# A change to a kernel

A Trainium2 kernel in Tile. Each change is traced through the code before it is run; then its result is given, and at the end why.

## The inputs

From the reference program:

~~~python
D_MODEL = 2048
BATCH = 1
SEQ = 256
DEPTH = 2
N_MIXERS = 4
HEAD_DIM = 128
GROUP_WIDTH = D_MODEL // N_MIXERS
MIX_WIDTH = N_MIXERS * GROUP_WIDTH
N_HEADS = GROUP_WIDTH // HEAD_DIM
Q_BLOCK = 128
ROPE_THETA = 10000.0
RMS_EPS = 1e-6
NEG_INF = -1e30
CMP_LEN = 32
CMP_STRIDE = 16
CMP_HIDDEN = HEAD_DIM
SEL_LEN = 64
SEL_TOPN = 16
WINDOW = 512
FORCED_BONUS = 1e6
MLA_Q_RANK = 384
MLA_KV_RANK = 128
MLA_NOPE = 128
MLA_ROPE = 64
MLA_V = 128
IN_WIDTH = sum(width for _, width in IN_SPLITS)
kernel_name = "hybrid_sb_nsa_fox_mla_layer"
_drawn_inputs = setup_inputs
def setup_inputs(seed: int = 0) -> dict:
    key = jax.random.key(seed)
    ks = jax.random.split(key, 17)
    f32 = jnp.float32
    def normal(k, shape, scale):
        return jax.random.normal(k, shape, f32) * scale
    def gain(k, shape):
        return 1.0 + 0.02 * jax.random.normal(k, shape, f32)
    flat = CMP_LEN * HEAD_DIM
    return {
        "x": normal(ks[0], (BATCH, SEQ, D_MODEL), 1.0),
        "pre_norm_g": gain(ks[1], (DEPTH, D_MODEL)),
        "post_norm_g": gain(ks[2], (DEPTH, D_MODEL)),
        "w_in": normal(ks[3], (DEPTH, D_MODEL, IN_WIDTH), D_MODEL ** -0.5),
        "b_in": normal(ks[4], (DEPTH, IN_WIDTH), 0.02),
        "w_out": normal(ks[5], (DEPTH, MIX_WIDTH, D_MODEL), MIX_WIDTH ** -0.5),
        "fox_forget_bias": jax.random.uniform(ks[6], (DEPTH, N_HEADS), f32, 1.0, 4.0),
        "nsa_cmp_pos_k": normal(ks[7], (DEPTH, CMP_LEN, HEAD_DIM), 0.02),
        "nsa_cmp_w1_k": normal(ks[8], (DEPTH, flat, CMP_HIDDEN), flat ** -0.5),
        "nsa_cmp_w2_k": normal(ks[9], (DEPTH, CMP_HIDDEN, HEAD_DIM), CMP_HIDDEN ** -0.5),
        "nsa_cmp_pos_v": normal(ks[10], (DEPTH, CMP_LEN, HEAD_DIM), 0.02),
        "nsa_cmp_w1_v": normal(ks[11], (DEPTH, flat, CMP_HIDDEN), flat ** -0.5),
        "nsa_cmp_w2_v": normal(ks[12], (DEPTH, CMP_HIDDEN, HEAD_DIM), CMP_HIDDEN ** -0.5),
        "mla_q_norm_g": gain(ks[13], (DEPTH, MLA_Q_RANK)),
        "mla_w_uq": normal(ks[14], (DEPTH, MLA_Q_RANK, N_HEADS * (MLA_NOPE + MLA_ROPE)), MLA_Q_RANK ** -0.5),
        "mla_kv_norm_g": gain(ks[15], (DEPTH, MLA_KV_RANK)),
        "mla_w_ukv": normal(ks[16], (DEPTH, MLA_KV_RANK, N_HEADS * (MLA_NOPE + MLA_V)), MLA_KV_RANK ** -0.5),
    }
def setup_inputs(seed=0):
    import zlib
    import numpy as np
    out = dict(_drawn_inputs(seed))
    spreads = {}
    factors = {'nsa_cmp_pos_k': 64.0, 'nsa_cmp_pos_v': 20.152, 'mla_q_norm_g': 8.0, 'mla_kv_norm_g': 8.0}
    for name, (base, spread) in spreads.items():
        noise = np.random.default_rng([zlib.crc32(name.encode()), seed]).standard_normal(out[name].shape)
        drawn = base * np.exp(spread * noise) if base else spread * noise
        out[name] = jnp.asarray(drawn.astype(out[name].dtype))
    for name, factor in factors.items():
        out[name] = (out[name] * factor).astype(out[name].dtype)
    return out
~~~

## The kernel

This version passes the check below. Parts that the changes do not touch are left out, as marked.

~~~python
from collections import deque
import numpy as np
import concourse.bass as bass
import concourse.bacc as bacc
import concourse.tile as tile
from concourse import mybir
# ... lines 7 to 12 stand in the diff
PSUM = bass.MemoryType.PSUM
D = 2048
S = 256
P = 128
L = 2
H = 4
# ... lines 19 to 21 left out
NEG = -1e30
SCALE = 128.0 ** -0.5
SCALE_MLA = 192.0 ** -0.5
SB_Q, SB_K, SB_V, SB_G = 0, 512, 1024, 1536
NSA_Q, NSA_KC, NSA_KW, NSA_G = 2048, 2560, 3072, 3340
FOX_Q, FOX_K, FOX_V, FOX_F, FOX_G = 3852, 4364, 4876, 5388, 5392
MLA_C, MLA_KR, MLA_G = 5904, 6416, 6480
CST = {}
def _layout():
# ... lines 31 to 37 stand in the diff
NCST = _layout()
def _constants():
    f = np.float32
    c = np.zeros((P, NCST), f)
    def put(name, v):
        a, b = CST[name]
        c[:, a:b] = np.asarray(v, f).reshape(P, b - a)
# ... lines 45 to 59 left out
    diag = np.where(i[None, :] <= i[:, None], 0.0, NEG)
    put("mask", np.concatenate([diag, np.zeros((P, P)), diag], 1))
    q = np.arange(S).reshape(2, P)
    n = np.arange(32)
    ok = (n[None, None, :] < 15) & (n[None, None, :] * 16 + 31 <= q[:, :, None])
    put("cadd", np.where(ok, 0.0, NEG).transpose(1, 0, 2))
    put("cmul", ok.astype(f).transpose(1, 0, 2))
    put("ntri", np.where(i[:, None] >= i[None, :], -1.0, 0.0))
# ... lines 68 to 85 stand in the diff
        self.kr, self.eng, self.key, self.base, self.per = kr, eng, key, base, per
    def __getattr__(self, name):
        f = getattr(self.eng, name)
# ... lines 89 to 97 left out
class Done:
    def __init__(self, kr):
        self.kr, self.t = kr, {}
    def add(self, key):
# ... lines 102 to 106 left out
        self.kr, self.eng = kr, eng
        self.issued = self.moved = 0.0
    def dma_start(self, out, src):
        n = 4
        for d in out.shape:
            n *= d
        self.issued = max(self.issued + 460, self.kr.dep)
        self.moved = max(self.moved, self.issued + 700) + n / 355
        self.came = self.moved + 900
        self.eng.dma_start(out, src)
# ... lines 117 to 122 left out
class Stream:
    RAW, BUFS = 3, 8
    def __init__(self, kr):
        self.kr = kr
# ... lines 127 to 130 left out
        self.parts = {}
# ... lines 132 to 136 left out
        kr = self.kr
# ... lines 138 to 156 left out
        kr = self.kr
        p, kk = divmod(self.his, 2)
# ... lines 159 to 169 left out
    def lo(self):
        kr = self.kr
        p, kk = divmod(self.los, 2)
        raw, w = self.raw[p]
        hi, lo = self.parts[p]
# ... lines 175 to 181 left out
    def tick(self, n=1):
        top = 2 * min(self.freed + self.BUFS - self.spare, len(self.specs))
        for _ in range(n):
            late = self.los - 2 * self.used < 4
# ... lines 186 to 198 left out
        self.kr.pt = max(self.kr.pt, self.end[2 * p], self.end[2 * p + 1] - 600)
        self.used += 1
        return self.parts[p]
    def free(self, n=1):
        for _ in range(n):
            del self.parts[self.freed]
            self.freed += 1
class Kernel:
    def __init__(self, nc, tc, a, pools):
        self.nc, self.tc, self.a = Engines(self, nc), tc, a
        self.__dict__.update(pools)
# ... lines 210 to 219 stand in the diff
        self.step()
        self.ws.tick()
    def now(self, at=0.0):
        self.dep = max(self.pt, at)
    def count(self, key, ns):
        self.clk[key] = max(self.clk[key], self.dep) + ns
        self.dep = self.clk[key] + 60
    def behind(self, key):
        return self.clk[key] - self.pt
    def step(self):
# ... lines 230 to 236 stand in the diff
                try:
                    ns = next(task[1])
                    task[0] = max(self.pt + ns, self.dep + 100)
                    if task[2]:
                        task[0] = self.pt
# ... lines 242 to 244 left out
                return True
        return False
    def spawn(self, gen, urgent=False):
# ... lines 248 to 261 stand in the diff
            yield 0
        task[2] = False
    def finish(self, key=None):
        n = 0
        while self.tasks if key is None else not self.done.at(key) <= self.pt:
            if not self.step():
                self.ws.tick()
                self.pt += 100
            n += 1
            assert n < 5000, key
    def pe(self, ns):
        self.pt += ns
        self.dep = max(self.dep, self.pt)
    def later(self, loads, key):
        def run(f, last):
            self.now()
            f()
            if last:
                self.done.t[key] = self.nc.sync.came
        for i, f in enumerate(loads):
            self.ws.side.append(lambda f=f, last=(i == len(loads) - 1): run(f, last))
    def consts(self):
        nc = self.nc
        self.ident = self.one.tile([P, P], F32, name="ident")
        nc.vector.memset(self.ident, 1.0)
        nc.gpsimd.affine_select(self.ident, self.ident, pattern=[[1, P]], compare_op=OP.is_equal, fill=0.0,
# ... lines 288 to 298 stand in the diff
        a, b = CST[name]
        return self.cst[:, a:b]
    def c3(self, name, n):
        return self.c(name).rearrange("p (t c) -> p t c", t=n)
    def bcast(self, src1d):
        t = self.bc.tile([P, 512], F32, name="bct")
        off = 0
        for s in src1d if isinstance(src1d, list) else [src1d]:
            w = s.shape[-1]
            self.nc.sync.dma_start(t[:, off:off + w],
# ... lines 309 to 320 stand in the diff
        if tag == "sp":
            t = self.ps.tile([P, 512], F32, name="sp", bufs=2)
        else:
            t = self.ps.tile([P, 512], F32, name="op", bufs=2)
        return t
# ... lines 326 to 337 left out
    def split(self, hi, lo, src):
        self.nc.scalar.activation(hi, src, AF.Copy)
        self.nc.vector.tensor_sub(lo, src, hi.bitcast(F32))
    def sigmoid(self, e, x):
        nc = self.nc
        nc.scalar.activation(e, x, AF.Exp, scale=-1.0)
        nc.scalar.activation(e, e, AF.Ln, bias=1.0)
        nc.scalar.activation(e, e, AF.Exp, scale=-1.0)
# ... lines 346 to 362 left out
    def turning(self, l, t, xt, new=None, after=None, came=None):
        nc = self.nc
        def steps(task):
# ... lines 366 to 369 left out
            for i in range(4):
# ... lines 371 to 386 left out
                for k in range(4):
                    kk = i * 4 + k
                    h = self.hcat[kk // 2][:, kk % 2, :]
                    hl.append((h[:, t * P:(t + 1) * P], h[:, S + t * P:S + (t + 1) * P]))
                    nc.scalar.activation(hl[k][0], ps[:, k * P:(k + 1) * P], AF.Copy, scale=g[:, kk:kk + 1])
                for k in range(4):
                    kk = i * 4 + k
                    nc.vector.scalar_tensor_tensor(hl[k][1], ps[:, k * P:(k + 1) * P], g[:, kk:kk + 1],
                                                   hl[k][0].bitcast(F32), op0=OP.mult, op1=OP.subtract)
# ... lines 396 to 402 stand in the diff
        if after is not None:
            after()
        ss = self.sm.tile([P, 4], F32, name="ni_ss")
        for i in range(4):
            junk = self.t512("junk")
            nc.scalar.activation(junk, self.part(xt, i), AF.Square, accum_out=ss[:, i:i + 1])
            yield 0
        if t == 0:
            self.rc_next = self.zp.tile([P, 2], F32, name="rc", bufs=2)
            self.rr_next = self.zp.tile([P, S], F32, name="rr", bufs=2)
        r = self.rc_next[:, t:t + 1]
        self.rsqrt(r, ss[:, 3:4], D, self.part_sums(ss))
        yield 0
        rep = self.t256("rep")[:, :P]
        nc.vector.tensor_copy(rep, r.to_broadcast([P, P]))
        yield 0
        yield from self.take(task, "op")
        tp = self.bank("op")
        nc.tensor.transpose(tp[:, :P], rep, self.ident)
        self.pe(107)
        nc.vector.tensor_copy(self.rr_next[:, t * P:(t + 1) * P], tp[:, :P])
        self.give("op")
        self.done.add(("r", l, t))
# ... lines 426 to 441 left out
    def accs(self, n):
        r = []
        for _ in range(n):
            m = self.mm.tile([P, 512], F32, name="mm")
            r.append(m)
        return r
    def chunk(self, blocks, evac):
# ... lines 449 to 454 stand in the diff
                    self.mm_t(row[0], hi, lo, b[1], ks)
                    if last:
                        evac(i, 0, row[0])
                else:
                    for t in range(2):
                        self.mm_k(row[t][:, :b[2]], self.h_at(ks, t), hi, lo, b[1], b[2], ks == 0, last)
# ... lines 461 to 466 stand in the diff
        acc = self.accs(2)
        dst = self.slot("kgrp").rearrange("p (t c) -> p t c", t=2)
        held = []
        def run(ks, t):
            self.finish(("h", l, t, ks // 2))
# ... lines 472 to 484 left out
        bias = self.k_bias(l, cols)
# ... lines 486 to 492 left out
        self.spawn(out, urgent=True)
# ... lines 494 to 502 left out
        for kk in range(2):
# ... lines 504 to 511 left out
        for kk in range(2):
# ... lines 513 to 524 left out
    def t_group(self, l, bias0, scale=None, gate=None, need=()):
        nc = self.nc
        dst = self.slot("tgrp")
        def evac(i, _, acc):
            d = dst[:, i * S:(i + 1) * S]
            u = self.evac_t(d, acc)
            def rest(task):
                for key in need:
                    yield from self.until(task, key)
                nc.vector.tensor_mul(d, u, self.rr)
                if gate is None:
                    yield 0
                    nc.scalar.activation(d, d, AF.Identity, bias=self.cols[:, bias0 + i:bias0 + i + 1],
                                         scale=1.0 if scale is None else scale)
                self.done.add((l, bias0, i))
            self.spawn(rest, urgent=True)
        self.chunk([("T", i * P) for i in range(4)], evac)
        if gate is not None:
            def silu(task):
                for hp in range(2):
                    sl = slice(hp * 512, (hp + 1) * 512)
                    for hh in range(2):
                        yield from self.until(task, (l, bias0, hp * 2 + hh))
                    e = self.t512("sig")
                    for hh in range(2):
                        c = bias0 + hp * 2 + hh
                        nc.scalar.activation(e[:, hh * S:(hh + 1) * S], dst[:, hp * 512 + hh * S:hp * 512 + (hh + 1) * S],
                                             AF.Exp, bias=self.ncols[:, c:c + 1], scale=-1.0)
                    nc.scalar.activation(e, e, AF.Ln, bias=1.0)
                    nc.scalar.activation(e, e, AF.Exp, scale=-1.0)
                    yield 0
                    for hh in range(2):
                        c = bias0 + hp * 2 + hh
                        d = dst[:, hp * 512 + hh * S:hp * 512 + (hh + 1) * S]
                        nc.vector.scalar_tensor_tensor(d, d, self.cols[:, c:c + 1], e[:, hh * S:(hh + 1) * S],
                                                       op0=OP.add, op1=OP.mult)
                    self.gate[gate, hp] = dst[:, sl]
                    self.done.add((l, "gate", gate, hp))
            self.spawn(silu)
# ... lines 564 to 574 stand in the diff
    def rope(self, dst, x, co, si, n, d):
        nc = self.nc
        half = d // 2
        tmp = self.t512("ropet")
        tmp = tmp[:, :n * d].rearrange("p (n d) -> p n d", n=n)
        nc.gpsimd.tensor_mul(tmp[:, :, :half], x[:, :, half:],
                             si[:, None, :half].to_broadcast([P, n, half]))
        nc.gpsimd.tensor_mul(tmp[:, :, half:], x[:, :, :half],
# ... lines 583 to 624 stand in the diff
        nc.tensor.matmul(o, v0, pt[:, :256], start=start, stop=False, skip_group_check=True)
        nc.tensor.matmul(o[:, 128:256], v1, pt[:, 256:384], start=False, stop=stop, skip_group_check=True)
        self.pe(650)
    def mix(self, l, g, hp, o):
        nc = self.nc
        m = self.t512("mixt")
        nc.vector.tensor_mul(m, o, self.gate[g, hp])
        m3 = m.rearrange("p (k c) -> p k c", k=2)
        if g not in self.mxh:
            self.mxh[g] = self.big.tile([P, 4, S], F32R, name="mxh", tag="big")
# ... lines 635 to 665 stand in the diff
            self.ci[name] = r
            r += n
        for name, v in (("posk", a["nsa_cmp_pos_k"][l]), ("posv", a["nsa_cmp_pos_v"][l])):
            loads.append(lambda r=r, v=v: nc.sync.dma_start(rows[r:r + 32, :], v))
            self.ci[name] = r
            r += 32
        ci = self.ci
        ci["sbg"], ci["foxqk"] = ci["sbqk"] + 12, ci["nsag"] + 4
        assert r <= 124
        self.later(loads, (l, "rows"))
        def turn(task):
# ... lines 677 to 680 left out
            self.cols_of[l] = self.zp.tile([P, P], F32, name="cols", bufs=2)
            nc.vector.tensor_copy(self.cols_of[l], tp[:, :P])
            nc.vector.tensor_scalar(self.cols_of[l][:, 124:128], self.cols_of[l][:, 0:4], SCALE, None, op0=OP.mult)
            self.ncols_of[l] = self.zp.tile([P, P], F32, name="ncols", bufs=2)
# ... lines 685 to 688 left out
    def mla(self, l, cq):
        nc = self.nc
        m = self.m = {}
        def pre(task):
# ... lines 693 to 702 left out
            for t in range(2):
# ... lines 704 to 706 left out
                for i, (a, b) in enumerate(((0, 384), (384, 512))):
                    nc.scalar.activation(junk[:, a:b], cq[:, t, a:b], AF.Square, scale=(b - a) ** -0.5,
                                         accum_out=ss[:, i:i + 1])
# ... lines 710 to 765 left out
            for t in range(2):
                o = self.bank("op")
# ... lines 768 to 770 left out
                nc.scalar.activation(v[:, t, :], o, AF.Copy)
                yield 0
# ... lines 773 to 784 stand in the diff
                  self.c3("cosr", 2)[:, t, :], self.c3("sinr", 2)[:, t, :], 4, 64)
        self.m["q3", t] = q3
    def mla_rope(self, l, nb):
        nc = self.nc
        m = self.m
        def rope(task):
            krs = []
            yield from self.until(task, "cst")
# ... lines 793 to 809 left out
                nc.vector.tensor_copy(m["qrT"][:, :, t * P:(t + 1) * P],
                                      tp[:, :256].rearrange("p (i c) -> p i c", i=2))
                nc.vector.tensor_copy(m["krT"][:, t * P:(t + 1) * P], tp[:, 256:384])
# ... lines 813 to 816 left out
    def nsa_kv(self, l):
        nc = self.nc
        b = self.bcast(self.a["b_in"][l, NSA_KC + 256:NSA_KC + 512])
        ci = self.ci["cmp"]
        sn = self.big.tile([P, 4, S], F32, name="sn", tag="big")
        self.sel, self.nkT = sn[:, 0:2, :], sn[:, 2:4, :]
# ... lines 823 to 843 left out
        def compress(task):
            yield from self.until(task, (l, "mla"))
            for i, (w1, w2) in enumerate((("nsa_cmp_w1_k", "nsa_cmp_w2_k"), ("nsa_cmp_w1_v", "nsa_cmp_w2_v"))):
# ... lines 847 to 861 left out
                for q in range(4):
                    yield from self.until(task, (l, "w1", i, q))
                    for j in range(8):
                        g = 32 * (j % 4)
                        nc.tensor.matmul(hp[g:g + 32, :P], blks[i][:, q * 8 + j, :], ws[q][:, j * P:(j + 1) * P],
                                         start=(q == 0 and j < 4), stop=(q == 3 and j >= 4),
                                         tile_position=(0, g), skip_group_check=True)
# ... lines 869 to 875 left out
                nc.tensor.matmul(h2[:, :P], hs, self.c("rep"), start=True, stop=True)
# ... lines 877 to 885 left out
                if i == 0:
# ... lines 887 to 891 left out
                    tp = self.bank("op")
                    nc.tensor.transpose(tp[:, :P], k1, self.ident)
                    nc.vector.tensor_copy(c, tp[:, :P])
                    self.kcT = c
                else:
                    nc.vector.tensor_copy(c, o[:, :P])
                    self.vc = c
                self.give("op")
# ... lines 900 to 911 stand in the diff
                self.rope(qq, q[:, t, :].rearrange("p (h d) -> p h d", h=4), self.c3("cos", 2)[:, t, :],
                          self.c3("sin", 2)[:, t, :], 4, P)
                qs.append(qq)
                yield 0
                yield from self.take(task, "sp")
                tp = self.bank("sp")
                for h in range(4):
                    nc.tensor.transpose(tp[:, h * P:(h + 1) * P], qq[:, h, :], self.ident)
                self.pe(430)
                nc.scalar.activation(q4[:, :, t * P:(t + 1) * P], tp.rearrange("p (h c) -> p h c", h=4),
                                     AF.Copy)
                self.give("sp")
            yield 0
            self.done.add((l, "nsa_q"))
        self.spawn(turn)
    def nsa_keys(self, l, nb):
        nc = self.nc
        br = self.sm.tile([P, 2, 12], F32, name="br")
        nc.scalar.activation(br, nb[:, :, 256:268], AF.Exp, scale=-1.0)
        nc.vector.tensor_scalar(br, br, 1.0, None, op0=OP.add)
        nc.vector.reciprocal(br, br)
        self.br = br.rearrange("p t (h b) -> p t h b", b=3)
        kT = self.nkT
        def turn(task):
            for t in range(2):
                kk = self.t256("kk").rearrange("p (i d) -> p i d", i=2)
# ... lines 938 to 951 left out
    def nsa_cmp(self, l):
        nc = self.nc
        def probs(task):
# ... lines 955 to 958 left out
            cp = self.bank("sp")
# ... lines 960 to 970 left out
            mx = self.sm.tile([P, 8], F32, name="cmx")
# ... lines 972 to 974 left out
            su = self.sm.tile([P, 8], F32, name="csu")
# ... lines 976 to 984 left out
            for t in range(2):
                nc.tensor.transpose(cp[:, t * P:(t + 1) * P],
                                    pc[:, t * 4:(t + 1) * 4, :].rearrange("p h n -> p (h n)"), self.ident)
            self.pe(220)
            self.pcT = self.zp.tile([P, S], F32, name="pcT", bufs=1)
            nc.vector.tensor_copy(self.pcT, cp[:, :S])
            self.give("sp")
# ... lines 992 to 1023 stand in the diff
                             skip_group_check=True)
# ... lines 1025 to 1079 stand in the diff
            x = self.slot("x")
            for j in range(2):
                c = i * 1024 + j * 512
                self.nc.sync.dma_start(x[:, j * 512:(j + 1) * 512], src[t * P:(t + 1) * P, c:c + 512])
            xs.append(x)
        return xs
    def out_proj(self, l, xsrc, dst):
# ... lines 1087 to 1091 left out
        def run(acc, i, w, toks):
            g, hp = ORDER[i]
# ... lines 1094 to 1143 left out
        for i in range(first, 8):
            run(acc, i, held[i], (1,))
            self.ws.free()
        evac(acc, 3, 1, g)
        post(1, xs[1])
    def layer(self, l, xsrc, dst):
        self.mxh, self.mxl, self.gate = {}, {}, {}
# ... lines 1151 to 1180 stand in the diff
            self.finish()
_NAMES = ("x", "pre_norm_g", "post_norm_g", "w_in", "b_in", "w_out", "fox_forget_bias",
          "nsa_cmp_pos_k", "nsa_cmp_w1_k", "nsa_cmp_w2_k", "nsa_cmp_pos_v", "nsa_cmp_w1_v", "nsa_cmp_w2_v",
          "mla_q_norm_g", "mla_w_uq", "mla_kv_norm_g", "mla_w_ukv")
def body(nc, tc, a, out):
    pools = {}
    from contextlib import ExitStack
    with ExitStack() as st:
        for name, bufs in (("one", 1), ("raw", Stream.RAW), ("whi", Stream.BUFS), ("wlo", Stream.BUFS), ("big", 20), ("bc", 3),
                           ("zp", 2), ("sm", 2)):
# ... lines 1191 to 1195 left out
        kr = Kernel(nc, tc, a, pools)
        kr.ws = Stream(kr)
# ... lines 1198 to 1216 left out
        kr.ws.load()
        for c in range(2, 4):
            for t in range(2):
# ... lines 1220 to 1227 stand in the diff
        kr.layer(1, x1, out)
def kernel(x, pre_norm_g, post_norm_g, w_in, b_in, w_out, fox_forget_bias,
           nsa_cmp_pos_k, nsa_cmp_w1_k, nsa_cmp_w2_k, nsa_cmp_pos_v, nsa_cmp_w1_v, nsa_cmp_w2_v,
           mla_q_norm_g, mla_w_uq, mla_kv_norm_g, mla_w_ukv):
    given = (x, pre_norm_g, post_norm_g, w_in, b_in, w_out, fox_forget_bias,
# ... lines 1233 to 1244 left out
~~~

## The check

Each version is built for the chip and then run in the instruction-level simulator with its race detector on. The run must end, and the outputs must be finite and agree with the reference within bounds. A version can fail by a data race, a semaphore race, a deadlock, NaN or inf, wrong values, a read of memory that it has not written, or a refusal by the build. The simulator fills memory that was never written with NaN and refuses most reads of bytes that still belong to an earlier tile. Tile gives a tile its slot at its first write; tiles of one tag take their slots in the order in which the code first writes them, while other ready work may be reordered; a deadlock over slots is found when the kernel is built. The race detector takes semaphore waits and drains, with what follows from them, as order. Queue order serves between TensorE's matmuls and transposes, except in the row-tile case below; on another engine it does not order a compute instruction's write after an earlier compute instruction's read, whatever the distance. It also counts as data races, when nothing orders them, two engines on one PSUM bank and 32-partition quadrant, reads included; two matmuls from different row tiles of one tiling mode into one bank and quadrant; and two Pool instructions in which different Q7 cores both read or both write the same 16 partitions, the cores being counted from each operand's start partition. A wait on an engine's compute instruction covers its earlier compute instructions. Most reads of SBUF or PSUM bytes last written under another tensor's name are refused, padding included.

## Change 1, to the kernel above

~~~diff
--- before.py
+++ after.py
@@ -7,6 +7,7 @@
 from concourse.bass_utils import run_bass_kernel_spmd
 F32 = mybir.dt.float32
 F32R = mybir.dt.float32r
+BF16 = mybir.dt.bfloat16
 AF = mybir.ActivationFunctionType
 OP = mybir.AluOpType
 AX = mybir.AxisListType
@@ -31,7 +32,7 @@
     off = 0
     for name, w in (("cos", 256), ("sin", 256), ("cosr", 128), ("sinr", 128),
                     ("cosc", 128), ("sinc", 128), ("mask", 384), ("cadd", 64), ("cmul", 64),
-                    ("ntri", 128), ("nones", 128), ("rep", 128), ("tri1", 256), ("sel", 4)):
+                    ("rep", 128), ("tri1", 256), ("sel", 7), ("ntri", 128), ("nones", 128)):
         CST[name] = (off, off + w)
         off += w
     return off
@@ -68,18 +69,20 @@
     put("nones", -np.ones((P, P)))
     put("tri1", np.concatenate([(i[:, None] <= i[None, :]).astype(f), np.ones((P, P))], 1))
     put("rep", (i[:, None] % 32 == i[None, :] % 32).astype(f))
-    sel = np.zeros((P, 4))
+    sel = np.zeros((P, 7))
     for h in range(4):
-        sel[h, h] = 1.0
-        sel[32 + h, h] = 1.0
+        for p in range(3):
+            for r in (4 * p + h, 32 + 4 * p + h):
+                sel[r, h] = 1.0
+                sel[r, 4 + p] = 1.0
     put("sel", sel)
     return c
 ORDER = [("mla", 0), ("mla", 1), ("nsa", 0), ("nsa", 1), ("sb", 0), ("sb", 1), ("fox", 0), ("fox", 1)]
 ROW0 = {"sb": 0, "nsa": 4, "fox": 8, "mla": 12}
-CHUNKS = [[(MLA_C, 512)], [(MLA_G, 512)], [(NSA_KW, 268), (MLA_KR, 64), (FOX_F, 4)], [(NSA_KC, 512)],
-          [(NSA_Q, 512)], [(NSA_G, 512)], [(SB_Q, 512)], [(SB_K, 512)], [(SB_V, 512)], [(SB_G, 512)],
+CHUNKS = [[(MLA_C, 512)], [(NSA_Q, 512)], [(NSA_KW, 268), (MLA_KR, 64), (FOX_F, 4)], [(MLA_G, 512)],
+          [(NSA_KC, 512)], [(NSA_G, 512)], [(SB_Q, 512)], [(SB_K, 512)], [(SB_V, 512)], [(SB_G, 512)],
           [(FOX_Q, 512)], [(FOX_K, 512)], [(FOX_V, 512)], [(FOX_G, 512)]]
-LAG = 1500
+LAG = 1000
 MAJOR = 6
 class Timed:
     def __init__(self, kr, eng, key, base, per):
@@ -210,10 +213,12 @@
         self.pt = self.dep = 0.0
         self.clk = {"v": 0.0, "s": 0.0, "g": 0.0}
         self.tasks = []
+        self.negr = None
+        self.hold = False
         self.free = {"sp": 2, "op": 2}
         self.freed = []
         self.done = Done(self)
-        self.cols_of, self.ncols_of, self.ci = {}, {}, {}
+        self.cols_of, self.ncols_of, self.fb, self.ci = {}, {}, {}, {}
         self.hcat, self.turn = {}, {}
     def pump(self, ns):
         self.pt += ns
@@ -230,7 +235,7 @@
         for f in [f for f in self.freed if f[0] <= self.pt]:
             self.freed.remove(f)
             self.free[f[1]] += 1
-        slow = max(self.behind("v"), self.behind("s")) > LAG
+        slow = self.hold or max(self.behind("v"), self.behind("s")) > LAG
         for i, task in enumerate(self.tasks):
             if task[0] <= self.pt and not (slow and not task[3]):
                 self.now()
@@ -248,14 +253,14 @@
         task = [self.pt, None, False, urgent]
         task[1] = gen(task)
         self.tasks.append(task)
-    def take(self, task, tag):
-        while not self.free[tag]:
+    def take(self, task, tag, n=1):
+        while self.free[tag] < n:
             task[2] = True
             yield 0
         task[2] = False
-        self.free[tag] -= 1
-    def give(self, tag):
-        self.freed.append((self.dep + 100, tag))
+        self.free[tag] -= n
+    def give(self, tag, n=1):
+        self.freed += [(self.dep + 100, tag)] * n
     def until(self, task, key):
         while not self.done.at(key) <= self.pt:
             task[2] = True
@@ -288,11 +293,11 @@
                                 base=0, channel_multiplier=-1)
         self.mhalf = self.one.tile([P, 2], F32, name="mhalf")
         nc.gpsimd.memset(self.mhalf, -0.5)
-        self.cst = self.one.tile([P, NCST], F32, name="cst")
-        self.fcb = self.one.tile([64, S], F32, name="fcb")
-        nc.vector.memset(self.fcb, 1.0)
-        self.fca = self.one.tile([64, S], F32, name="fca")
-        nc.vector.memset(self.fca, 1.0)
+        self.cst = self.one.tile([P, NCST - 2 * P], F32, name="cst")
+        self.fcb = self.one.tile([64, S], BF16, name="fcb")
+        nc.gpsimd.memset(self.fcb, 1.0)
+        self.fca = self.one.tile([64, S], BF16, name="fca")
+        nc.gpsimd.memset(self.fca, 1.0)
         self.lfp = self.one.tile([P, 2, 64], F32, name="lfp")
         nc.vector.memset(self.lfp, 0.0)
     def c(self, name):
@@ -309,12 +314,12 @@
                                      bass.AP(tensor=s.tensor, offset=s.offset, ap=[[0, P], [1, w]]))
             off += w
         return t
-    def t512(self, name):
-        return self.zp.tile([P, 512], F32, name=name, tag="t512", bufs=4)
-    def t256(self, name):
-        return self.zp.tile([P, 256], F32, name=name, tag="t256", bufs=6)
+    def t512(self, name, dt=F32):
+        return self.zp.tile([P, 512], dt, name=name, tag="t512", bufs=6)
+    def t256(self, name, dt=F32):
+        return self.zp.tile([P, 256], dt, name=name, tag="t256", bufs=6)
     def t384(self, name):
-        return self.zp.tile([P, 384], F32, name=name, tag="t384", bufs=5)
+        return self.zp.tile([P, 384], F32, name=name, tag="t384", bufs=4)
     def slot(self, name):
         return self.big.tile([P, 1024], F32, name=name, tag="big")
     def bank(self, tag):
@@ -396,7 +401,7 @@
                 self.give("sp")
                 self.done.add(("h", l, t, i))
                 yield 0
-            self.spawn(lambda task: self.factor(task, l, t, xt, after), urgent=True)
+            self.spawn(lambda task: self.factor(task, l, t, xt, after))
         self.spawn(steps, urgent=True)
     def factor(self, task, l, t, xt, after):
         nc = self.nc
@@ -449,6 +454,7 @@
         acc = [self.accs(1 if b[0] == "T" else 2) for b in blocks]
         for ks in range(NK // 2):
             last = ks == NK // 2 - 1
+            self.hold = last
             hi, lo = self.ws.get()
             for i, (b, row) in enumerate(zip(blocks, acc)):
                 if b[0] == "T":
@@ -461,6 +467,7 @@
                         if last:
                             evac(i, t, row[t])
             self.ws.free()
+        self.hold = False
     def first_chunk(self, l, cols):
         w = sum(n for _, n in cols)
         major = MAJOR if l else 0
@@ -564,11 +571,13 @@
         return dst, [(l, bias0, i) for i in range(4)]
     def k_bias(self, l, cols):
         return self.bcast([self.a["b_in"][l, c0:c0 + n] for c0, n in cols])
-    def k_group(self, l, cols):
+    def k_group(self, l, cols, need=None):
         w = sum(n for _, n in cols)
         b = self.k_bias(l, cols)
         dst = self.slot("kgrp").rearrange("p (t c) -> p t c", t=2)
         def evac(i, t, acc):
+            if need is not None:
+                self.finish(need)
             self.k_out(dst[:, t, :w], acc[:, :w], t, b[:, :w])
         self.chunk([("K", 0, w)], evac)
         return dst
@@ -583,42 +592,54 @@
                              si[:, None, half:].to_broadcast([P, n, half]))
         nc.vector.tensor_mul(dst, x, co[:, None, :].to_broadcast([P, n, d]))
         nc.vector.tensor_add(dst, dst, tmp)
-    def attend(self, pairs, scale, o, v0, v1, start, stop, gate=None):
-        nc = self.nc
-        sp = self.bank("sp")
-        n = len(pairs)
-        for a, q0, s1 in ((0, 0, 128), (128, 128, 256)):
-            for i, (q, k) in enumerate(pairs):
-                nc.tensor.matmul(sp[:, a:a + s1], q[:, q0:q0 + P], k[:, :s1], start=(i == 0),
-                                 stop=(i == n - 1))
-        self.pe(650 * n)
-        z = self.t384("z")
-        mx = self.sm.tile([P, 2], F32, name="mx", bufs=4)
-        nm = self.sm.tile([P, 2], F32, name="nm", bufs=4)
-        su = self.sm.tile([P, 2], F32, name="su", bufs=4)
+    def attend(self, items, scale):
+        nc = self.nc
+        sps = [self.bank("sp") for _ in items]
+        n = len(items[0][0])
+        for i in range(n):
+            for a, q0, s1 in ((0, 0, 128), (128, 128, 256)):
+                for sp, (pairs, *_) in zip(sps, items):
+                    q, k = pairs[i]
+                    nc.tensor.matmul(sp[:, a:a + s1], q[:, q0:q0 + P], k[:, :s1], start=(i == 0 and a == 0),
+                                     stop=(i == n - 1), skip_group_check=True)
+                    self.pe(1.7 * s1 if q.dtype == F32 else 0.43 * s1)
+        zs, sums = [], []
         m = self.c("mask")
-        for i, (a, b) in enumerate(((0, 128), (128, 384))):
-            nc.vector.tensor_tensor_reduce(z[:, a:b], sp[:, a:b], m[:, a:b], 1.0, NEG, OP.add, OP.max,
-                                           mx[:, i:i + 1])
-        nc.vector.tensor_scalar(nm, mx, -scale, None, op0=OP.mult)
+        halves = ((0, 128), (128, 384))
+        for sp in sps:
+            z = self.t384("z")
+            mx = self.sm.tile([P, 2], F32, name="mx", bufs=4)
+            nm = self.sm.tile([P, 2], F32, name="nm", bufs=4)
+            su = self.sm.tile([P, 2], F32, name="su", bufs=4)
+            for i, (a, b) in enumerate(halves):
+                nc.vector.tensor_tensor_reduce(z[:, a:b], sp[:, a:b], m[:, a:b], 1.0, NEG, OP.add, OP.max,
+                                               mx[:, i:i + 1])
+            nc.vector.tensor_scalar(nm, mx, -scale, None, op0=OP.mult)
+            yield 0
+            for i, (a, b) in enumerate(halves):
+                nc.scalar.activation(z[:, a:b], z[:, a:b], AF.Exp, bias=nm[:, i:i + 1], scale=scale,
+                                     accum_out=su[:, i:i + 1])
+            zs.append(z)
+            sums.append(su)
         yield 0
-        for i, (a, b) in enumerate(((0, 128), (128, 384))):
-            nc.scalar.activation(z[:, a:b], z[:, a:b], AF.Exp, bias=nm[:, i:i + 1], scale=scale,
-                                 accum_out=su[:, i:i + 1])
+        for z, su, item in zip(zs, sums, items):
+            nc.vector.reciprocal(su, su)
+            if item[-1] is not None:
+                nc.vector.tensor_mul(su, su, item[-1])
+            for i, (a, b) in enumerate(halves):
+                nc.vector.tensor_scalar(z[:, a:b], z[:, a:b], su[:, i:i + 1], None, op0=OP.mult)
         yield 0
-        nc.vector.reciprocal(su, su)
-        if gate is not None:
-            nc.vector.tensor_mul(su, su, gate)
-        for i, (a, b) in enumerate(((0, 128), (128, 384))):
-            nc.vector.tensor_scalar(z[:, a:b], z[:, a:b], su[:, i:i + 1], None, op0=OP.mult)
+        pts = []
+        for sp, z in zip(sps, zs):
+            for i in range(3):
+                nc.tensor.transpose(sp[:, i * P:(i + 1) * P], z[:, i * P:(i + 1) * P], self.ident)
+            self.pe(330)
+            pt = self.t384("pt")
+            nc.scalar.activation(pt, sp[:, :384], AF.Copy)
+            pts.append(pt)
         yield 0
-        for i in range(3):
-            nc.tensor.transpose(sp[:, i * P:(i + 1) * P], z[:, i * P:(i + 1) * P], self.ident)
-        self.pe(330)
-        pt = self.t384("pt")
-        nc.scalar.activation(pt, sp[:, :384], AF.Copy)
-        yield 0
-        self.pv(o, v0, v1, pt, start, stop)
+        for pt, (_, o, v0, v1, start, stop, _) in zip(pts, items):
+            self.pv(o, v0, v1, pt, start, stop)
         yield 0
     def pv(self, o, v0, v1, pt, start=True, stop=True):
         nc = self.nc
@@ -635,31 +656,33 @@
             self.mxl[g] = self.big.tile([P, 4, S], F32R, name="mxl", tag="big")
         self.split(self.mxh[g][:, hp * 2:hp * 2 + 2, :], self.mxl[g][:, hp * 2:hp * 2 + 2, :], m3)
         self.done.add((l, "mix", g, hp))
-    def lanes(self, l, g, head, need=()):
+    def lanes(self, l, g, heads, need=(), banks=1):
         for hp in range(2):
             def lane(task, hp=hp):
                 for key in need:
                     yield from self.until(task, key)
                 yield from self.take(task, "op")
-                yield from self.take(task, "sp")
+                yield from self.take(task, "sp", banks)
                 o = self.bank("op")
-                for hh in range(2):
-                    yield from head(hp * 2 + hh, o[:, hh * S:(hh + 1) * S])
-                self.give("sp")
+                o = [o[:, hh * S:(hh + 1) * S] for hh in range(2)], o
+                yield from heads(hp, o[0])
+                self.give("sp", banks)
                 yield from self.until(task, (l, "gate", g, hp))
-                self.mix(l, g, hp, o)
+                self.mix(l, g, hp, o[1])
                 self.give("op")
             self.spawn(lane)
     def vectors(self, l):
         nc, a = self.nc, self.a
         rows = self.zp.tile([P, P], F32, name="rows", bufs=1)
+        fb = self.fb[l] = self.zp.tile([P, 4], F32, name="fb")
+        v = a["fox_forget_bias"][l]
         nc.gpsimd.memset(rows, 0.0)
         b = a["b_in"][l]
         lay = [("sbqk", b[0:2048]), ("cmp", b[NSA_KC:NSA_KC + 256]), ("nsag", b[NSA_G:NSA_G + 1536]),
                ("foxg", b[FOX_G:FOX_G + 512]), ("mlag", b[MLA_G:MLA_G + 512]),
                ("qng", a["mla_q_norm_g"][l]), ("kvng", a["mla_kv_norm_g"][l])]
         r = 0
-        loads = []
+        loads = [lambda v=v: nc.sync.dma_start(fb, bass.AP(tensor=v.tensor, offset=v.offset, ap=[[0, P], [1, H]]))]
         for name, v in lay:
             n = v.shape[-1] // P
             loads.append(lambda r=r, n=n, v=v: nc.sync.dma_start(rows[r:r + n, :], v.rearrange("(r c) -> r c", c=P)))
@@ -773,12 +796,17 @@
             self.give("op")
             self.done.add((l, "mla"))
         self.spawn(pre)
-        def head(h, o):
-            r0, hp = 64 * (h % 2), h // 2
-            return self.attend([(m["qn"][:, h * S:(h + 1) * S], m["kn"][:, h * S:(h + 1) * S]),
-                                (m["qrT"][r0:r0 + 64, hp, :], m["krT"][r0:r0 + 64, :])], SCALE_MLA, o,
-                               m["v"][:, 0, h * P:(h + 1) * P], m["v"][:, 1, h * P:(h + 1) * P], True, True)
-        self.mla_head = head
+        def heads(hp, o):
+            items = []
+            for hh in range(2):
+                h = 2 * hp + hh
+                r = slice(64 * hh, 64 * hh + 64)
+                items.append(([(m["qn"][:, h * S:(h + 1) * S], m["kn"][:, h * S:(h + 1) * S]),
+                               (m["qrT"][r, hp, :], m["krT"][r, :])], o[hh],
+                              m["v"][:, 0, h * P:(h + 1) * P], m["v"][:, 1, h * P:(h + 1) * P],
+                              hh == 0, True, None))
+            return self.attend(items, SCALE_MLA)
+        self.mla_heads = heads
     def rope_q(self, t, qr):
         q3 = self.t256("q3")
         self.rope(q3.rearrange("p (h d) -> p h d", h=4), qr.rearrange("p (h d) -> p h d", h=4),
@@ -900,12 +928,16 @@
                 yield 0
             self.done.add((l, "cmp"))
         self.spawn(compress)
-    def nsa_q(self, l):
-        nc = self.nc
-        q = self.k_group(l, [(NSA_Q, 512)])
+    def nsa_q(self, l, need):
+        nc = self.nc
+        q = self.k_group(l, [(NSA_Q, 512)], need)
         self.nqT = self.slot("nqT")
         q4 = self.nqT.rearrange("p (h c) -> p h c", h=4)
         def turn(task):
+            yield from self.until(task, "cst")
+            if self.negr is None:
+                self.negr = self.one.tile([P, 2 * P], F32R, name="negr")
+                nc.scalar.activation(self.negr, self.neg, AF.Copy)
             qs = []
             for t in range(2):
                 qq = self.t512("qq").rearrange("p (h d) -> p h d", h=4)
@@ -992,32 +1024,36 @@
             yield 0
             self.done.add((l, "nsa_c"))
         self.spawn(probs)
-    def nsa_head(self, nb):
-        def head(h, o):
-            q = self.nqT[:, h * S:(h + 1) * S]
-            self.nc.tensor.matmul(o, self.vc[32 * h:32 * h + 32, :], self.pcT[32 * h:32 * h + 32, :], start=True,
-                                  stop=False, skip_group_check=True, tile_position=(32 * h, 0))
-            self.pe(430)
-            yield from self.attend([(q, self.nkT[:, 0, :])], SCALE, o, self.sel[:, 0, P:], self.sel[:, 1, P:],
-                                   False, False, self.br[:, :, h, 1])
-            yield from self.attend([(q, self.nkT[:, 1, :])], SCALE, o, nb[:, 0, 128:256], nb[:, 1, 128:256],
-                                   False, True, self.br[:, :, h, 2])
-        return head
+    def nsa_heads(self, nb):
+        def heads(hp, o):
+            for hh in range(2):
+                h = 2 * hp + hh
+                r = slice(32 * h, 32 * h + 32)
+                self.nc.tensor.matmul(o[hh], self.vc[r, :], self.pcT[r, :], start=(hh == 0), stop=False,
+                                      skip_group_check=True, tile_position=(32 * h, 0))
+                self.pe(430)
+                q = self.nqT[:, h * S:(h + 1) * S]
+                yield from self.attend([([(q, self.nkT[:, 0, :])], o[hh], self.sel[:, 0, P:], self.sel[:, 1, P:],
+                                         False, False, self.br[:, :, h, 1])], SCALE)
+                yield from self.attend([([(q, self.nkT[:, 1, :])], o[hh], nb[:, 0, 128:256], nb[:, 1, 128:256],
+                                         False, True, self.br[:, :, h, 2])], SCALE)
+        return heads
     def fox_cum(self, l, nb):
         nc = self.nc
-        fb = self.bcast(self.a["fox_forget_bias"][l])
+        fb = self.fb[l]
         f = self.sm.tile([P, 2, 4], F32, name="ff")
-        nc.vector.tensor_add(f, nb[:, :, 332:336], fb[:, None, :4].to_broadcast([P, 2, 4]))
+        nc.vector.tensor_add(f, nb[:, :, 332:336], fb[:, None, :].to_broadcast([P, 2, 4]))
         e = self.sm.tile([P, 2, 4], F32, name="fe")
         nc.scalar.activation(e, f, AF.Abs)
         nc.scalar.activation(e, e, AF.Exp, scale=-1.0)
         nc.scalar.activation(e, e, AF.Ln, bias=1.0)
         nc.vector.scalar_tensor_tensor(e, f, 0.0, e, op0=OP.min, op1=OP.subtract)
         lfp = self.lfp
-        nc.vector.tensor_scalar(lfp[:, :, 0:4], e, -1.0 / SCALE, None, op0=OP.mult)
-        nc.vector.tensor_scalar(lfp[:, :, 32:36], e, 1.0 / SCALE, None, op0=OP.mult)
+        for p in range(3):
+            nc.vector.tensor_scalar(lfp[:, :, 4 * p:4 * p + 4], e, -1.0 / SCALE, None, op0=OP.mult)
+            nc.vector.tensor_scalar(lfp[:, :, 32 + 4 * p:36 + 4 * p], e, 1.0 / SCALE, None, op0=OP.mult)
         def cum(task):
-            yield 0
+            yield from self.until(task, "cst")
             yield from self.take(task, "op")
             cp = self.bank("op")
             nc.tensor.matmul(cp[:64, :256], lfp[:, 0, :], self.c("tri1"), start=True, stop=False,
@@ -1025,55 +1061,94 @@
             nc.tensor.matmul(cp[:64, 128:256], lfp[:, 1, :], self.c("tri1")[:, :128], start=False, stop=True,
                              skip_group_check=True)
             self.pe(650)
-            nc.vector.tensor_copy(self.fcb[0:32, :], cp[0:32, :256])
-            nc.vector.tensor_copy(self.fca[32:64, :], cp[32:64, :256])
-            self.give("op")
-            yield 0
+            a, _ = CST["sel"]
+            sel = [self.cst[0:64, a + 4 + p:a + 5 + p] for p in range(3)]
+            rem = self.t256("frem")[:64, :]
+            keep = self.t256("fkeep")[:64, :]
+            for p in range(3):
+                b = self.zp.tile([64, S], BF16, name="fpart", tag="fpart", bufs=3)
+                src = cp[:64, :256] if p == 0 else rem
+                nc.scalar.activation(b, src, AF.Copy)
+                if p == 0:
+                    nc.vector.tensor_scalar(keep, b, sel[0], None, op0=OP.mult)
+                else:
+                    nc.vector.scalar_tensor_tensor(keep, b, sel[p], keep, op0=OP.mult, op1=OP.add)
+                if p < 2:
+                    nc.vector.tensor_sub(rem, src, b)
+                if p == 0:
+                    self.give("op")
+                yield 0
+            nc.vector.tensor_copy(self.fcb[0:32, :], keep[0:32, :])
+            nc.vector.tensor_copy(self.fca[32:64, :], keep[32:64, :])
             self.done.add((l, "cum"))
         self.spawn(cum)
-    def fox_head(self, q, k, v):
-        def head(h, o):
-            fa = self.t256("fa")[:64, :]
+    def fox_heads(self, q, k, v):
+        def heads(hp, o):
             a, _ = CST["sel"]
-            self.nc.vector.tensor_scalar(fa, self.fca, self.cst[0:64, a + h:a + h + 1], None, op0=OP.mult)
+            for hh in range(2):
+                h = 2 * hp + hh
+                fa = self.zp.tile([64, S], BF16, name="fa", tag="fpart", bufs=3)
+                self.nc.vector.tensor_scalar(fa, self.fca, self.cst[0:64, a + h:a + h + 1], None, op0=OP.mult)
+                yield 0
+                yield from self.attend([([(q[:, h * S:(h + 1) * S], k[:, h * S:(h + 1) * S]), (fa, self.fcb)], o[hh],
+                                         v[:, 0, h * P:(h + 1) * P], v[:, 1, h * P:(h + 1) * P], hh == 0, True,
+                                         None)], SCALE)
+        return heads
+    def sb_heads(self, q, k, v):
+        nc = self.nc
+        def strict(x):
+            x = x.rearrange("p (h c) -> p h c", h=2)[:, :, :P]
+            nc.gpsimd.affine_select(x, x, pattern=[[0, 2], [1, P]], compare_op=OP.is_gt, fill=0.0, base=0,
+                                    channel_multiplier=-1)
+        def heads(hp, o):
+            za, zb = self.bank("sp"), self.bank("sp")[:, :256]
+            for hh in range(2):
+                h = 2 * hp + hh
+                kk, qq = k[:, h * S:(h + 1) * S], q[:, h * S:(h + 1) * S]
+                nc.tensor.matmul(za[:, hh * S:(hh + 1) * S], kk[:, :P], qq, start=(hh == 0), stop=False,
+                                 skip_group_check=True)
+                nc.tensor.matmul(zb[:, hh * P:(hh + 1) * P], kk[:, P:], qq[:, P:], start=(hh == 0), stop=False,
+                                 skip_group_check=True)
+                self.pe(650)
+            parts = []
+            for z, mk in ((za, self.t512), (zb, self.t256)):
+                e = mk("sbe")
+                nc.scalar.activation(e, z, AF.Abs)
+                nc.scalar.activation(e, e, AF.Exp, scale=-1.0)
+                nc.scalar.activation(e, e, AF.Ln, bias=1.0)
+                nc.vector.scalar_tensor_tensor(e, z, 0.0, e, op0=OP.max, op1=OP.add)
+                strict(e)
+                parts.append((e, mk))
+                yield 0
+            for i, (e, mk) in enumerate(parts):
+                hi, lo = mk("sbhi", F32R), mk("sblo", F32R)
+                self.split(hi, lo, e)
+                parts[i] = (hi, lo)
             yield 0
-            yield from self.attend([(q[:, h * S:(h + 1) * S], k[:, h * S:(h + 1) * S]), (fa, self.fcb)], SCALE,
-                                   o, v[:, 0, h * P:(h + 1) * P], v[:, 1, h * P:(h + 1) * P], True, True)
-        return head
-    def sb_head(self, q, k, v):
-        nc = self.nc
-        def strict(x):
-            for c0 in (0, 256):
-                nc.gpsimd.affine_select(x[:, c0:c0 + P], x[:, c0:c0 + P], pattern=[[1, P]],
-                                        compare_op=OP.is_gt, fill=0.0, base=0, channel_multiplier=-1)
-        def head(h, o):
-            kk, qq = k[:, h * S:(h + 1) * S], q[:, h * S:(h + 1) * S]
-            zp = self.bank("sp")
-            nc.tensor.matmul(zp[:, :256], kk[:, :P], qq, start=True, stop=False, skip_group_check=True)
-            nc.tensor.matmul(zp[:, 256:384], kk[:, P:], qq[:, P:], start=False, stop=False,
-                             skip_group_check=True)
-            self.pe(650)
-            e = self.t384("z")
-            nc.scalar.activation(e, zp[:, :384], AF.Abs)
-            nc.scalar.activation(e, e, AF.Exp, scale=-1.0)
-            nc.scalar.activation(e, e, AF.Ln, bias=1.0)
-            nc.vector.scalar_tensor_tensor(e, zp[:, :384], 0.0, e, op0=OP.max, op1=OP.add)
-            strict(e)
+            nt, no = self.negr[:, :P], self.negr[:, P:]
+            late = za.rearrange("p (h c) -> p h c", h=2)[:, :, P:]
+            for i in range(2):
+                ea, eb = parts[0][i], parts[1][i]
+                nc.tensor.matmul(za, nt, ea, start=False, stop=False, skip_group_check=True)
+                nc.tensor.matmul(late, no, eb.rearrange("p (h c) -> p h c", h=2), start=False, stop=(i == 1),
+                                 skip_group_check=True)
+                nc.tensor.matmul(zb, nt, eb, start=False, stop=(i == 1), skip_group_check=True)
+            self.pe(870)
+            wa, wb = self.t512("sbw"), self.t256("sbw")
+            nc.scalar.activation(wa, za, AF.Exp)
+            nc.scalar.activation(wb, zb, AF.Exp)
+            strict(wa)
+            strict(wb)
             yield 0
-            nt, no = self.c("ntri"), self.c("nones")
-            nc.tensor.matmul(zp[:, :256], nt, e[:, :256], start=False, stop=False, skip_group_check=True)
-            nc.tensor.matmul(zp[:, 128:256], no, e[:, 256:384], start=False, stop=False,
-                             skip_group_check=True)
-            nc.tensor.matmul(zp[:, 256:384], nt, e[:, 256:384], start=False, stop=True,
-                             skip_group_check=True)
-            self.pe(860)
-            w = self.t384("pt")
-            nc.scalar.activation(w, zp[:, :384], AF.Exp)
-            strict(w)
+            for hh in range(2):
+                h = 2 * hp + hh
+                nc.tensor.matmul(o[hh], v[:, 0, h * P:(h + 1) * P], wa[:, hh * S:(hh + 1) * S], start=(hh == 0),
+                                 stop=False, skip_group_check=True)
+                nc.tensor.matmul(o[hh][:, P:], v[:, 1, h * P:(h + 1) * P], wb[:, hh * P:(hh + 1) * P], start=False,
+                                 stop=True, skip_group_check=True)
+            self.pe(1300)
             yield 0
-            self.pv(o, v[:, 0, h * P:(h + 1) * P], v[:, 1, h * P:(h + 1) * P], w)
-            yield 0
-        return head
+        return heads
     def load_x(self, src, t):
         xs = []
         for i in range(2):
@@ -1151,30 +1226,29 @@
         cq = self.first_chunk(l, CHUNKS[0])
         ci = self.ci
         self.mla(l, cq)
-        self.finish((l, "cq"))
-        self.t_group(l, ci["mlag"], gate="mla", need=[(l, "cols")])
+        self.nsa_q(l, (l, "cq"))
         nb = self.k_group(l, CHUNKS[2])
         self.mla_rope(l, nb)
         self.fox_cum(l, nb)
-        self.lanes(l, "mla", self.mla_head, [(l, "mla"), (l, "mla_rope")])
+        self.lanes(l, "mla", self.mla_heads, [(l, "mla"), (l, "mla_rope")], 2)
         if l + 1 < L:
             self.gcols(l + 1)
             self.vectors(l + 1)
+        self.t_group(l, ci["mlag"], gate="mla")
         self.nsa_kv(l)
         self.nsa_keys(l, nb)
-        self.nsa_q(l)
         self.nsa_cmp(l)
-        self.lanes(l, "nsa", self.nsa_head(nb), [(l, "nsa_k"), (l, "nsa_c")])
+        self.lanes(l, "nsa", self.nsa_heads(nb), [(l, "nsa_k"), (l, "nsa_c")])
         self.t_group(l, ci["nsag"], gate="nsa")
         q, qd = self.t_group(l, 124, scale=SCALE)
         k, kd = self.t_group(l, ci["sbqk"] + 4)
         v = self.k_group(l, [(SB_V, 512)])
-        self.lanes(l, "sb", self.sb_head(q, k, v), qd + kd)
+        self.lanes(l, "sb", self.sb_heads(q, k, v), qd + kd, 2)
         self.t_group(l, ci["sbg"], gate="sb")
         q, qd = self.t_group(l, ci["foxqk"])
         k, kd = self.t_group(l, ci["foxqk"] + 4)
         v = self.k_group(l, [(FOX_V, 512)])
-        self.lanes(l, "fox", self.fox_head(q, k, v), [(l, "cum")] + qd + kd)
+        self.lanes(l, "fox", self.fox_heads(q, k, v), [(l, "cum")] + qd + kd)
         self.t_group(l, ci["foxg"], gate="fox")
         self.out_proj(l, xsrc, dst)
         if l + 1 == L:
@@ -1220,8 +1294,10 @@
                 load(c, t)
         kr.finish((0, "gcol"))
         kr.vectors(0)
-        kr.later([lambda i=i, j=min(i + 512, NCST): kr.nc.sync.dma_start(kr.cst[:, i:j], a["cst"][:, i:j])
-                  for i in range(0, NCST, 512)], "cst")
+        n = NCST - 2 * P
+        kr.neg = kr.t256("neg")
+        kr.later([lambda i=i, j=min(i + 512, n): kr.nc.sync.dma_start(kr.cst[:, i:j], a["cst"][:, i:j])
+                  for i in range(0, n, 512)] + [lambda: kr.nc.sync.dma_start(kr.neg, a["cst"][:, n:])], "cst")
         for t in range(2):
             kr.turning(0, t, xs[t], came=came)
         kr.layer(0, x0, x1)
~~~

### Trace

1. Hunks in order.
- `BF16` added; `ntri`, `nones` moved last; `sel` widened to 7 columns.
- `CHUNKS` reordered, `LAG`, `hold`, counted `take`/`give`, non-urgent `factor`: emission order.
- `cst` loses 256 columns; `fca`, `fcb` become bf16, memset on GpSimd.
- `t512` bufs 4→6, `t384` 5→4.
- `k_group(need)`.
- `attend` takes items: one `sp` bank each, new `start` flags.
- `lanes` takes 1 or 2 `sp` banks, shares `o`.
- `fb` tile; `mla` heads; `negr` in `nsa_q`; `nsa_heads`.
- `fox_cum` three-part bf16 split, tag `fpart`; `fox_heads`.
- `sb_heads`: `za`, `zb`, float32r parts.
- `layer` reordered; `kr.neg` on tag `t256`.

2. Constants. Widths: 256+256+4·128+384+64+64+128+256+7 = 1927, plus 256 gives NCST = 2183. `cst` is 1927 wide, loaded as 0:512 … 1536:1927. `a["cst"][:, n:]` is 256 wide, matching `neg`. The old readers `self.c("ntri")`, `self.c("nones")` leave with `sb_head`; `nt`, `no` now slice `negr`.

3. Chunk order. `CHUNKS`: MLA_C, NSA_Q, NSA_KW group, MLA_G, NSA_KC, NSA_G. `layer`: `first_chunk`, `nsa_q`, `k_group(CHUNKS[2])`, `t_group(mlag)`, `nsa_kv`, `t_group(nsag)`. They agree. The gate loses `need=[(l, "cols")]`; `self.cols` is read two chunks later than the `cq` wait; its assignment is left out.

4. `attend` flags. Order for n=2: i=0,a=0 `start=True`; i=0,a=128 `start=False`; then i=1. The Trainium skill, PSUM — Partial Sum Buffer, states that a first matmul clears the written-bits of the whole bank on its quadrants, and a later one overwrites where bits are clear. Columns 128:384 are overwritten at i=0, accumulated at i=1. Columns 0:128 keep their bits, since no second `start` follows. The values are right.

5. Shared `o` bank. `start=(hh == 0)` clears all 512 columns over 128 partitions; head 1 writes `o[:, 256:512]` with `start=False`, overwrites, and `pv` adds on 384:512. In `nsa_heads` the compressed matmul of head 1 overwrites 256:512 and the two `pv` calls add. Head 0's data stays, as head 1 writes only columns 256:512.

6. MLA rope pair. Is there a row-tile conflict? At i=1, item 0 uses partitions 0:64 into `sps[0]`, item 1 uses 64:128 into `sps[1]`: different row tiles, different banks. At hp=1 the `bufs=2` slots are reused, item 0 again allocated first; the release of each slot waits on `nc.scalar.activation(pt, sp[:, :384], AF.Copy)`, which follows the TensorE transposes. That wait orders the reuse.

7. NSA compressed matmul. h=0: `tile_position=(0, 0)` into `o[0]`; h=1: `(32, 0)` into `o[1]`. Both are 32-row tiles, in one bank, all four quadrants: the pattern the check counts unless a semaphore orders them. Between them: `pv` of head 0 reads `pt`, written by the ScalarE copy, which waits on transposes issued after the h=0 matmul in program order. A wait covers earlier TensorE instructions, so the h=0 matmul is complete at that `pv`. The h=1 matmul has inputs ready early and writes disjoint columns; could Tile issue it directly after h=0's? Old code carried `start=True`; new code has `start=False`. Same-bank TensorE pairs get queue order; if that order is the traced one, h=1 follows head 0's last `pv` and is covered. The structure of writes into this bank is the same as before apart from the flag; a hoist remains a possible race.

8. `fox_cum`. `lfp` columns 0:12 and 32:44 hold three copies; `cp[:64]` rows 4p+h and 32+4p+h are cumulative sums. p=0: `b`=bf16(cp), `keep`=b·sel[4], `rem`=cp−b. p=1: `keep`+=b·sel[5], `rem`−=b in place. p=2: `keep`+=b·sel[6] only. Row 4p+h of `keep` holds part p, exactly bf16. ScalarE and VectorE both read `cp`; `tensor_sub` reads `b`, so it waits for the ScalarE read. One PSUM input only; all SBUF inputs start at partition 0, and the 32:64 copy has one input.

9. FoX bias. `fa` = `fca`·sel[h]: rows 4p+h are 1, rows 32+4p+h hold parts of +cum[q]/SCALE, the rest 0. Against `fcb` (rows 0:32 parts of −cum, rows 32:64 ones) the sum is cum[q]−cum[k]. Both operands bf16, accumulating onto an fp32 matmul's result. `fb` is written by the first `later` load; Tile needs it traced before `fox_cum`, two or more chunks of `tick` later; `tick`'s body is left out.

10. `sb_heads` values. `za` = [head][256 queries] for keys 0:128, `zb` = [head][128]. `strict` with `[[0, 2], [1, P]]` masks columns :128 of each head in both. `late` = `za` columns 128:256, 384:512, bits set, gets −Σ over keys 128:256: the old `no` term. hi and lo accumulate over i=0,1. The output `late` is a 3-D pattern of 256 columns in one bank. `wa`, `wb` feed `o[hh]` as before. The two `strict` calls touch different tiles from partition 0, each core on its own 16 partitions.

11. float32r. `sbhi`, `sblo` come from `split`, the same writer `mix` uses for `mxh`. `negr` is produced by a ScalarE copy instead of a DMA, since the Trainium skill, DMA: Bandwidth & Descriptors, says a float32r destination is a cast needing GpSimd. Values −1 and 0 are exact.

12. Slots. `sb` takes both `sp` banks, so hp=1 starts after hp=0's `give("sp", 2)`. `t512` in a lane: `sbe`, `sbhi`, `sblo`, `sbw`, then `mixt`; `sbe` ends at `split`. With silu's `sig` and evac tiles, 6 slots appear to suffice. `t384` with two items: 2 `z` + 2 `pt` = 4, exactly `bufs=4`; both `sp` banks are held, so no other `attend` runs. No other `t384` user is printed. `neg` holds one `t256` slot until the `nsa_q` turn of layer 0; `rem`, `keep` hold two across yields, beside `q3`, `kk`, `rep`. The peak cannot be formed from printed lines. `fpart`: three `b`, freed before `fa`.

13. Space, bytes per partition: `cst` 8720→7708 (−1012); `fca`,`fcb` −1024; `negr` +1024; `t512` +4096; `t384` −1536; `fpart` +1536; `fb` about +64. Net about +3150. Big 80 KiB and the stream pools are of unprinted size, so the total cannot be formed.

14. `big` tag: `nqT` and the q `kgrp` now live from chunk 1; the MLA gate slot comes later. MLA lanes hold `op` while awaiting the gate from chunk 3, whose `silu` takes no bank, so it can complete.

15. Weighing. No fault is certain. Possible ones: a slot deadlock on `t256`/`big`, SBUF space, and the row-tile pair of step 7. That pair is the riskiest access, closed by the `pt` copy that head 0's `pv` waits on, provided traced order holds. The forecast is a pass.

Verdict before the run: it passes the check (chance of passing: 62 in 100).

### Result

The version passed the check.

## Why change 1 passed

A near version failed with a data race:

~~~text
PsumBankConflict: PSUM bank conflict (core 0): PE WRITE(op_2530) and the earlier PE WRITE(op_2530) both use PSUM bank 4, partitions 0-31, and nothing orders them: the earlier instruction is PE instruction #1181 and engine PE is only synchronized with PE instructions through #1171. PSUM collision: two Tensor Engine matmuls from different row tiles (stationary operands at SBUF partitions 0 and 32, tiling mode 32x128) write the same PSUM bank quadrant (partitions 0-127 and 0-127) without ordering. The PE array runs different row tiles of one tiling mode concurrently; on trn2 this is NRT error 1004 (PSUM_COLLISION) at 4 or more fp32 columns per matmul and silently wrong sums at 1-2 columns.
[cut]
~~~

From that version to this one:

~~~diff
--- before.py
+++ after.py
@@ -1032,7 +1032,5 @@
                 self.nc.tensor.matmul(o[hh], self.vc[r, :], self.pcT[r, :], start=(hh == 0), stop=False,
                                       skip_group_check=True, tile_position=(32 * h, 0))
-            self.pe(430)
-            for hh in range(2):
-                h = 2 * hp + hh
+                self.pe(430)
                 q = self.nqT[:, h * S:(h + 1) * S]
                 yield from self.attend([([(q, self.nkT[:, 0, :])], o[hh], self.sel[:, 0, P:], self.sel[:, 1, P:],
~~~

The place most exposed was the compressed matmul in `nsa_heads`. Heads `2 * hp` and `2 * hp + 1` use `tile_position=(32 * h, 0)`, two different 32-row tiles, and write `o[0]` and `o[1]`, halves of one `op` bank, on all 128 partitions. The check's rule, repeated in the message and in the Trainium skill, PSUM — Partial Sum Buffer, is that matmuls from different row tiles of one tiling mode into one bank and quadrant need synchronization; queue order does not serve.

In the near version the loop closed before `self.pe(430)`, so both matmuls were issued ahead of any `attend`. The message names stationary operands at partitions 0 and 32 in tiling mode 32x128, which fits h=0 and h=1.

Here both `attend` calls of head 0 stand between them. Head 0's `pv` reads `pt`, written by `nc.scalar.activation(pt, sp[:, :384], AF.Copy)`, which waits for transposes issued after the h=0 matmul. A wait on an engine's compute instruction covers its earlier compute instructions, so TensorE is synchronized past h=0 before h=1 issues. The old `nsa_head` had the same protection, one head per call. A run on a chip: not run.

The trace in hindsight. Step 7 decided it: it named the row-tile pair and the `pt` copy that orders it. The near version's message confirms that this was the live risk. The space items of step 13 recount to +3084 bytes without `fb`, whose padded size was a guess. Steps 3, 9, 12 and 13 rested on left-out lines: the `self.cols` assignment, `tick`, the `t256` users, the pool sizes. The result settles, for this build, that the h=1 matmul was not left unordered, that the slots of `t256`, `t384` and `big` suffice, that SBUF fits, and that `fb` is written before its read.

To carry over. When a loop over heads is regrouped and its matmuls use different row tiles of one tiling mode in `tile_position` while writing one PSUM bank and quadrant, check that a wait covering the first matmul or an explicit drain lies between them in TensorE's issue order. Disjoint columns of the bank do not remove the conflict.
